# A change to a kernel

A Trainium2 kernel in raw Bass. Each change is traced through the code before it is run; then its result is given, and at the end why.

## The inputs

From the reference program:

~~~python
D_MODEL = 1024
BATCH = 1
SEQ = 512
DEPTH = 1
D_MIX = D_MODEL
D_LRU = D_MIX // 2
LRU_HEADS = 8
LRU_HEAD_DIM = D_LRU // LRU_HEADS
CONV_WIDTH = 4
LRU_C = 8.0
D_FOURIER = D_MIX - D_LRU
FOURIER_GROUPS = 4
FOURIER_GROUP_DIM = D_FOURIER // FOURIER_GROUPS
D_IN_PROJ = 2 * D_LRU + D_FOURIER
N_EXPERTS = 16
CAPACITY_FACTOR = 2
D_FF_EXPERT = 2 * D_MODEL
EPS = 1e-6
CHUNK = 64
LEFT_CHUNKS = 8
BAND_CHUNKS = LEFT_CHUNKS + 1
BAND = BAND_CHUNKS * CHUNK
N_HEADS = 8
HEAD_DIM = 64
ATTN_WIDTH = N_HEADS * HEAD_DIM
MAX_REL = 128
N_REL = CHUNK + MAX_REL
ATTN_SCALE = 1.0 / math.sqrt(HEAD_DIM)
NEG_INF = -1e30
SSM_WIDTH = 512
SSM_GROUP = 16
SSM_GROUPS = SSM_WIDTH // SSM_GROUP
SSM_STATE = 64
DT_MIN = 0.001
DT_MAX = 0.1
NORM_EPS = 1e-6
IN_COLS = 4 * ATTN_WIDTH + 2 * SSM_WIDTH + 2 * D_MODEL
SPLITS = list(np.cumsum([ATTN_WIDTH, ATTN_WIDTH, ATTN_WIDTH, ATTN_WIDTH, SSM_WIDTH, SSM_WIDTH, D_MODEL])[:])
_drawn_inputs = setup_inputs
def setup_inputs(seed=0):
    out = dict(first_inputs(seed))
    for name, value in second_inputs(seed + 1).items():
        if name != "x":
            out[name + "_2"] = value
    return out
def setup_inputs(seed=0):
    import zlib
    import numpy as np
    out = dict(_drawn_inputs(seed))
    spreads = {}
    factors = {'norm1_g': 3.136,
     'conv_b': 2.914,
     'lru_ba_f': 8.0,
     'lru_bx_f': 8.0,
     'lru_ba_b': 8.0,
     'lru_bx_b': 8.0,
     'norm2_g': 3.665,
     'normf_g': 2.712,
     'norm_gain_2': 8.0,
     'rel_bias_2': 8.0,
     'ssm_a_re_2': 64.0,
     'ssm_a_im_2': 64.0,
     'ssm_log_dt_2': 64.0,
     'ssm_b_re_2': 64.0,
     'ssm_b_im_2': 64.0,
     'ssm_c_re_2': 64.0,
     'ssm_c_im_2': 64.0,
     'b_glu_2': 53.947,
     'gate_bias_2': 40.359,
     'final_gain_2': 7.792}
    for name, (base, spread) in spreads.items():
        noise = np.random.default_rng([zlib.crc32(name.encode()), seed]).standard_normal(out[name].shape)
        drawn = base * np.exp(spread * noise) if base else spread * noise
        out[name] = __import__('jax').numpy.asarray(drawn.astype(out[name].dtype))
    for name, factor in factors.items():
        out[name] = (out[name] * factor).astype(out[name].dtype)
    return out
~~~

## The kernel

This version passes the check below. Parts that the changes do not touch are left out, as marked.

~~~python
from contextlib import ExitStack
import numpy as np
import concourse.bass as bass
from concourse import mybir
f32, f32r = mybir.dt.float32, mybir.dt.float32r
ALU = mybir.AluOpType
ACT = mybir.ActivationFunctionType
AX = mybir.AxisListType.X
P = 128
S = 512
D = 1024
TT = S // P
KT = D // P
# ... lines 14 to 41 left out
UNIT = 2048
RING = 12
RING2 = 3
B1_UNITS = 12
WIDE = 2 * UNIT
E_UNITS = 12
WIDE_RING = RING // 2
EARLY = 3
MOE_RING = WIDE_RING + EARLY
LENT, EXTRA = 5, 10
TURN = 3
FIRST = (0, 1, 3, 2, 4, 5)
# ... lines 54 to 57 left out
MOE_END = B1_UNITS + NE * E_UNITS
COLS = [("g1", KT), ("g2", KT), ("gb2", KT), ("conv_w", CONV * CT), ("conv_b", CT),
# ... lines 60 to 71 left out
class Jobs:
    def __init__(self, bank_full, unit_used):
        self.bank_full, self.unit_used = bank_full, unit_used
        self.uses, self.told, self.of, self.turn = [0] * 8, [0] * 8, {}, 0
    def add(self, name, bank=None, unit=None):
        if bank is None:
            bank = self.turn
            self.turn = (self.turn + 1) % 8
        if unit is None:
            self.told[bank] += 1
            end = (self.bank_full[bank], self.told[bank])
        else:
            end = (self.unit_used, unit + 1)
        self.of[name] = (bank, self.uses[bank], end)
        self.uses[bank] += 1
# ... lines 87 to 92 left out
def build(nc, x, cols_d, cst_d, wbd_d, w_in, dft_s, w_out, w_gate, w_up, w_down, gf_d, w_in2, relp,
          bc_d, w_glu, w_ao, w_so, w_out2, gfin_d, out, u_dram, y_dram, x_dram, l_dram):
    with ExitStack() as ctx:
# ... lines 96 to 111 left out
        ring = [area(f"ring{s}", s * UNIT, UNIT) for s in range(RING)]
        ring_r = [area_r(f"ring{s}_r", s * UNIT, UNIT) for s in range(RING)]
        wide = [area(f"wide{s}", s * WIDE, WIDE) for s in range(WIDE_RING)]
        xres = area("xres", RING * UNIT, TT, D)
# ... lines 116 to 120 left out
        hT_lo2 = area_r("hT_lo2", RING * UNIT, KT, S)
        extra = area("extra", ends["xres"], WIDE)
# ... lines 123 to 138 left out
        hi_b1 = ring_r[4:6] + [area_r(f"hi{i}", ends["conv"] + i * UNIT, UNIT) for i in range(2)]
        mix_hi = [hT_hi[:, g, :] for g in range(CT)] + [area_r(f"mix_hi{g}", 3 * UNIT + g * S, S) for g in range(CT)]
# ... lines 141 to 169 left out
        slot_x2 = area("slot_x2", 11 * UNIT, 512)
        chosenT = area_r("chosenT", ends["gsel"], S)
        slot_hi, slot_lo = (area_r(n, ends["th"] + i * 512, 512) for i, n in enumerate(("slot_hi", "slot_lo")))
        lent = area("lent", ends["xinT"], WIDE)
        assert ends["lent"] == ends["eo"]
        first_rows = area("first_rows", ends["gsel"], 512)
        early = [area(f"early{EARLY - 1}", ends["nrm"], WIDE)]
        early += [area(f"early{i}", ends["eo"] + i * WIDE, WIDE) for i in range(EARLY - 1)]
        xT = [area("xT_a", ends["mixT"], KT // 2, S), area("xT_b", ends["gt"], KT // 2, S)]
        qT = area("qT", 0 * UNIT, CT, S)
        kT = area("kT", 1 * UNIT, CT, S)
        v_s = area("v_s", 2 * UNIT, TT, LRU)
        zaT = area("zaT", 3 * UNIT, CT, S)
        zsT = area("zsT", 11 * UNIT, CT, S)
        gaT = area("gaT", 6 * UNIT, KT, S)
        assert ends["gaT"] <= RING * UNIT
        hi_b2 = [ring_r[s] for s in B2_HI]
        att_a = area("att_a", ends["xres"], 10 * P)
        att_b = area("att_b", ends["att_a"], 6 * P)
        att_c = area("att_c", 8 * UNIT, 4 * P)
        pT_b = area("pT_b", ends["att_c"], 10 * P)
        assert ends["pT_b"] <= 9 * UNIT
# ... lines 192 to 215 left out
        gfb = area("gfb", ends[f"early{EARLY - 2}"], D)
        prep = area("prep", ends["wext"], 24, GP)
        prot = area("prot", ends["prep"], 2, GP, NCH // 2)
        assert ends["gsT"] <= ends["toep"] and ends["prot"] <= ends["toep"]
        za_hi = area_r("za_hi", ends["pT"], CT, S)
        y_hi = area_r("y_hi", ends["za_hi"], CT, S)
        ga_hi = area_r("ga_hi", ends["pT"], KT, S)
        ys_hi = area_r("ys_hi", ends["bbd"], CT, S)
        za_lo, y_lo, ys_lo, ga_lo = (area_r(f"{n}_lo", ends[n] - w * S, w, S)
                                     for n, w in (("zaT", CT), ("qT", CT), ("kT", CT), ("gaT", KT)))
        assert ends["ga_hi"] <= ends["bbd"]
        yT = qT
        ysT = kT
        pTs = (pT, pT_b)
        ATT = [[(att_a, 0), (att_a, P), (att_a, 3 * P), (att_a, 6 * P)],
               [(att_c, 3 * P), (att_b, 4 * P), (att_c, 0), (att_b, 0)]]
        def att_tile(h, q):
            v, at = ATT[h % 2][q]
            return v[:, at:at + (q + 1) * P]
        bank = [ctx.enter_context(nc.psum_tensor(f"bank{b}", [P, 512], f32)) for b in range(8)]
        def sem(name):
            return ctx.enter_context(nc.semaphore(name))
# ... lines 238 to 243 stand in the diff
        x_saved, x_back = sem("x_saved"), sem("x_back")
        bank_full = [sem(f"bank_full{b}") for b in range(8)]
        bank_read = [sem(f"bank_read{b}") for b in range(8)]
        x_in = [sem(f"x_in{t}") for t in range(TT)]
        cols_in, cst_in, gf_in, rel_in = sem("cols_in"), sem("cst_in"), sem("gf_in"), sem("rel_in")
        bc_in, gfin_in = sem("bc_in"), sem("gfin_in")
        dve_step, act_step, pool_step = sem("dve_step"), sem("act_step"), sem("pool_step")
        square_sum, root_mean, normed = sem("square_sum"), sem("root_mean"), sem("normed")
        folded = sem("folded")
        pad_zero, halves, lam_ln, k_ready = (
            sem("pad_zero"), sem("halves"), sem("lam_ln"), sem("k_ready"))
        swap_in, decay_ready, gate_squared = sem("swap_in"), sem("decay_ready"), sem("gate_squared")
        conv_ready, acts_ready, m2_ready, root_ready, lru_done = (
            sem("conv_ready"), sem("acts_ready"), sem("m2_ready"), sem("root_ready"), sem("lru_done"))
        gelu_in, gelu_tanh, gt_free = sem("gelu_in"), sem("gelu_tanh"), sem("gt_free")
        soft_in, aff_ready, pos_ready = (
            sem("soft_in"), sem("aff_ready"), sem("pos_ready"))
        nearly, sel_ready, gsel_ready, tanh_ready, act_ready = (
            sem("nearly"), sem("sel_ready"), sem("gsel_ready"), sem("tanh_ready"), sem("act_ready"))
        u_out, u_in, y_out, y_in = sem("u_out"), sem("u_in"), sem("y_out"), sem("y_in")
        l_out, toep_in = sem("l_out"), sem("toep_in")
        prep_in, prep_exp, prep_sin, sin_arg = (
            sem("prep_in"), sem("prep_exp"), sem("prep_sin"), sem("sin_arg"))
        wext_ready, wc_ready, pw_ready, states_ready = (
            sem("wext_ready"), sem("wc_ready"), sem("pw_ready"), sem("states_ready"))
        bbd_ready, ygelu_in, ytanh, y_ready = (
            sem("bbd_ready"), sem("ygelu_in"), sem("ytanh"), sem("y_ready"))
        max_ready, exp_ready, prob_ready = sem("max_ready"), sem("exp_ready"), sem("prob_ready")
        th_ready, glu_ready, merged = sem("th_ready"), sem("glu_ready"), sem("merged")
        between, final_ready, stored = sem("between"), sem("final_ready"), sem("stored")
        x_sums, gained, gained_sums = sem("x_sums"), sem("gained"), sem("gained_sums")
        x_root = sem("x_root")
        gf_half_in, pairs_ready, slot_sums, slot_gained = (
            sem("gf_half_in"), sem("pairs_ready"), sem("slot_sums"), sem("slot_gained"))
        slot_root, slot_high, slot_low, slot_x2_ready, slot_x2_out = (
            sem("slot_root"), sem("slot_high"), sem("slot_low"), sem("slot_x2_ready"), sem("slot_x2_out"))
        down_rows = [sem(f"down_rows{i}") for i in range(2)]
        jobs = Jobs(bank_full, unit_used)
# ... lines 282 to 286 left out
        W_LRU, W_DFT = 5, 6
        jobs.turn = 0
        in_units = (0, 1, 2, 3, 4, 7)
        for what, n in order_b1:
            if what == "in":
                jobs.add(f"in{n}", unit=in_units[n // 2] if n % 2 else None)
            elif what == "four":
                for half in range(2):
                    jobs.add(f"four{n}_{half}")
            elif what == "lru":
                for i in range(4):
                    jobs.add(f"lru{n}_{i}", unit=W_LRU if (n, i) == (CT - 1, 3) else None)
            elif what == "mid":
# ... lines 300 to 302 left out
                jobs.add(f"cos{n}", unit=W_DFT if n == CT - 1 else None)
        for o in range(8):
            jobs.add(f"out{o}", unit=B1_UNITS - 1 if o == 7 else None)
        for t in range(TT):
            for h in range(2):
                jobs.add(f"xb{t}_{h}", jobs.bank(f"out{2 * t + h}"))
        jobs.add("logitT", jobs.bank("out0"))
        jobs.add("logits", jobs.bank("out1"))
        jobs.add("scoreT", 2)
        jobs.add("posT", 3)
        jobs.uses[0] += 2
        jobs.told[0] += 2
        moe_uses, moe_told = list(jobs.uses), list(jobs.told)
        EU = [3, 3, 2, 1, 1, 2, 2, 2]
        EF = [3, 2, 1, 1, 1, 2, 2, 1]
        SCATTER = (1, 2, 3, 4, 5, 6, 7, 0)
        LU = [0, 2, 1, 0, 0, 1, 3, 0]
        LF = [0, 1, 0, 0, 0, 1, 3, 1]
        LAST = NE - 1
        for b in range(8):
            jobs.uses[b] += LAST * EU[b] + LU[b]
            jobs.told[b] += LAST * EF[b] + LF[b]
        for k in range(KT):
# ... lines 326 to 337 stand in the diff
        SCORE_AT = {t: (b, sum((q + 1) * P for _, q in tiles[:n])) for b, tiles in enumerate(SCORE_TILES)
                    for n, t in enumerate(tiles)}
        for b in range(6):
            jobs.add(f"score0_{b}", b if b < 5 else 7)
        for n, name in enumerate(("st_re", "st_im")):
            jobs.add(f"{name}_0", 5 + n)
        for i in range(STEPS):
            odd, (one, other) = i % 2, ((6, 7), (7, 6))[i // 2 % 2]
            if i == HEADS:
                jobs.turn = 5
            for n in range(2):
                jobs.add(f"gate{2 * i + n}", ((5, one), (other, 5))[odd][n] if i < HEADS else None, M + 8 + i if n else None)
            if odd and i < HEADS:
                p = i // 2
                for a, b, at in ((0, 0, 0), (1, 0, 3), (0, 1, 1), (1, 1, 4), (0, 2, 2), (1, 2, other)):
                    jobs.add(f"probT{2 * p + a}_{b}", at)
                jobs.add(f"lags_{p}", one)
                jobs.add(f"pv{p}", other)
                if p + 1 < PAIRS:
                    for b in range(6):
                        jobs.add(f"score{p + 1}_{b}", b if b < 5 else one)
            if not odd and i <= HEADS:
                c = i // 2
# ... lines 361 to 379 left out
        def slot_of(unit):
            return unit % RING if unit < MOE_END else B2_SLOTS[unit - MOE_END]
        moe_ring = [wide[s] for s in FIRST] + early
        def place(n):
            return n - (n > LENT) - (n > EXTRA)
        before_in_ring = {place(n): n for n in range(4 * E_UNITS) if n not in (LENT, EXTRA)}
        last_of = {s: B1_UNITS + max(n for n in range(E_UNITS, NE * E_UNITS) if place(n) % MOE_RING == i)
                   for i, s in enumerate(FIRST)}
        loads_b1 = [sum(u % RING == s for u in range(B1_UNITS)) for s in range(RING)]
        def loaded(eng, unit):
            s = slot_of(unit)
# ... lines 391 to 395 left out
        def view(unit, inner):
            return ring[slot_of(unit)].rearrange("p (k n) -> p k n", n=inner)
        split_units = [*in_units[:5], W_DFT, in_units[5], *range(8, B1_UNITS), *range(M, M + 30)]
        split_tiles = [f"{n}{k}" for n, w in (("xT", KT), ("four", 2), ("mix", CT), ("lru", CT), ("yT", KT), ("za", CT), ("y", CT),
                                              ("ys", CT), ("ga", KT)) for k in (Y_ORDER if n == "yT" else range(w))]
        split_tiles = [h for t in split_tiles for h in ([t + "_0", t + "_1"] if t[:4] == "four" else [t])]
        split_tiles.insert(split_tiles.index("mix0"), "mid")
        in_sbuf = [t for t in split_tiles if t not in jobs.of]
        def hi_of(unit):
            if unit >= M:
                return hi_b2[(unit - M) % 2]
            if unit in in_units:
                return ring_r[RING - 2 + in_units.index(unit) % 2]
            return hi_dft if unit == W_DFT else hi_b1[unit - 8]
        def high_stands(eng, tile):
            eng.wait_ge(hi_ready, split_tiles.index(tile) + 1)
        def both_stand(eng, tile):
            if tile in jobs.of:
                was_read(eng, tile)
            else:
                eng.wait_ge(lo_ready, in_sbuf.index(tile) + 1)
# ... lines 417 to 420 left out
        def both(unit, inner):
            return view_r(hi_of(unit), inner), view_r(ring_r[slot_of(unit)], inner)
# ... lines 423 to 432 left out
        def _(sp):
            def load(unit, src, inner):
                s = slot_of(unit)
                if unit >= MOE_END:
                    v = unit - MOE_END
                    past = [k for k in range(v) if B2_SLOTS[k] == s]
                    last = MOE_END + past[-1] if past else last_of[s // 2]
                    sp.wait_ge(unit_used, last + 1)
                    if v == SLOT8_BACK:
                        sp.wait_ge(*jobs.end(f"pv{PAIRS - 1}"))
                elif unit >= RING:
                    sp.wait_ge(unit_used, unit - RING + 1)
                sp.dma_start(view(unit, inner), src).then_inc(ring_full[s], 16)
            for t in range(TT):
                sp.dma_start(xres[:, t, :], x[t * P:(t + 1) * P, :]).then_inc(x_in[t], 16)
            w_in_k = w_in.rearrange("(k p) n -> p k n", p=P)
            for i, c in enumerate((0, 1, 4, 5, 2, 3)):
                load(in_units[i], w_in_k[:, :, 256 * c:256 * c + 256], 256)
                if i == 1:
                    load(W_LRU, wbd_d.rearrange("p (k n) -> p k n", n=P), P)
            sp.dma_start(ring[W_DFT][:, 0:NDFT], dft_s).then_inc(ring_full[W_DFT], 16)
            w_out_m = w_out.rearrange("(m p) n -> p m n", p=P)
            for u, m in enumerate((4, 6, 0, 2)):
                if u >= 2:
# ... lines 457 to 462 stand in the diff
                    src = w[bass.ds(e, 1), 2 * j * P:(2 * j + 2) * P, :].rearrange("a (p i) n -> p (a i n)", i=2)
                else:
                    j = m - KT
                    src = w_down[bass.ds(e, 1), 4 * j * P:(4 * j + 4) * P, :].rearrange("a (p i) n -> p (a i n)", i=4)
                    if parts:
                        sp.dma_start(dst[:, 0:2 * D], src[:, 0:2 * D]).then_inc(down_rows[0], 16)
                        sp.dma_start(dst[:, 2 * D:3 * D], src[:, 2 * D:3 * D]).then_inc(down_rows[1], 16)
                        dst, src = dst[:, 3 * D:], src[:, 3 * D:]
# ... lines 471 to 477 stand in the diff
                    sp.wait_ge(*jobs.end("posT"))
                    load_expert(0, n, lent, lent_full)
                else:
                    if q < WIDE_RING:
                        sp.wait_ge(unit_used, (6, 9, 9, 7, 9, B1_UNITS - 1)[FIRST[q]] + 1)
                    elif q == WIDE_RING:
# ... lines 484 to 497 stand in the diff
                            sp.wait_ge(unit_used, i * (TURN * E_UNITS) + (B1_UNITS + n - MOE_RING + 1))
                        load_expert(i * TURN + (r + 1), m, moe_ring[q % MOE_RING], moe_full[q % MOE_RING],
                                    final and (r, m) == (TURN - 1, E_UNITS - 1))
            load_turn(0, first=True)
            with sp.Fori(1, NE // TURN - 1) as i:
                load_turn(i)
            load_turn(NE // TURN - 1, final=True)
            w2 = w_in2.rearrange("(k p) n -> p k n", p=P)
            order = [8, 9, 0, 1, 2, 3, 4, 5, 6, 7, 10, 11] + list(range(12, 20))
            for u, c in enumerate(order):
                load(MOE_END + u, w2[:, :, 256 * c:256 * c + 256], 256)
                if u == RING2 - 1:
                    for t in range(TT):
                        sp.wait_ge(between, t + 1)
                        sp.dma_start(x_dram[t * P:(t + 1) * P, :], added[:, t, :]).then_inc(x_saved, 16)
            sp.wait_ge(x_saved, 16 * TT)
            sp.wait_ge(slot_x2_out, 16)
            sp.wait_ge(*jobs.end(f"pv{PAIRS - 1}"))
            sp.dma_start(added, x_dram.rearrange("(t p) n -> p t n", p=P)).then_inc(x_back, 16)
            k_ao, k_glu, k_so = (w.rearrange("(k p) n -> p k n", p=P) for w in (w_ao, w_glu, w_so))
            for u, (k_w, c) in enumerate(((k_ao, 0), (k_glu, 512), (k_glu, 0), (k_ao, 512), (k_so, 0), (k_so, 512))):
                load(MOE_END + 20 + u, k_w[:, :, c:c + 512], 512)
            for i in range(4):
                load(MOE_END + 26 + i, w_out2.rearrange("(m p) n -> p m n", p=P)[:, 2 * i:2 * i + 2, :], D)
            for o in range(2 * TT):
                t, h = o // 2, slice(o % 2 * 512, o % 2 * 512 + 512)
                sp.wait_ge(final_ready, o + 1)
                sp.dma_start(out[t * P:(t + 1) * P, h], added[:, t, h]).then_inc(stored, 16)
            sp.wait_ge(stored, 16 * 2 * TT)
        @block.tensor
        def _(pe):
# ... lines 529 to 547 left out
            def split(unit):
                pe.wait_ge(w_lo, split_units.index(unit) + 1)
            def product(dst, a, b, first, last):
                pe.matmul(dst, a[0], b[1], start=first, stop=False)
                pe.matmul(dst, a[1], b[0], start=False, stop=False)
                return pe.matmul(dst, a[0], b[0], start=False, stop=last)
# ... lines 554 to 564 left out
            def top_first(unit, names, tiles, low, order):
                w_top, w_rest = both(unit, 256)
                pe.wait_ge(w_hi, split_units.index(unit) + 1)
# ... lines 568 to 604 left out
            def out_project(prefix, rows, unit0, ms, rows_ready, router=False):
                for u, m0 in enumerate(ms):
# ... lines 607 to 622 left out
                    if not tail:
                        last.then_inc(unit_used, 1)
            pe.wait_ge(cst_in, 16)
            transposes("xT", 0, nrm)
            for what, n in order_b1:
# ... lines 628 to 630 left out
                elif what == "in":
# ... lines 632 to 635 left out
                elif what == "four":
# ... lines 637 to 645 left out
                elif what == "mid":
# ... lines 647 to 651 left out
                elif what == "lru":
# ... lines 653 to 657 left out
                    for d in range(2):
                        one, two = start(f"lru{n}_{2 * d}"), start(f"lru{n}_{2 * d + 1}")
                        for a in range(2):
                            here, there = slice(64 * a, 64 * a + 64), slice(64 - 64 * a, 128 - 64 * a)
                            first = pe.matmul(one[here, :], wbd[here, 8 * d + n, here], conv[here, n, :],
# ... lines 663 to 665 left out
                        finish(f"lru{n}_{2 * d}", first)
                        finish(f"lru{n}_{2 * d + 1}", second)
                else:
# ... lines 669 to 674 left out
                    w = [v[:, 0:NDFT].rearrange("p (k n) -> p k n", n=HW) for v in (hi_dft, ring_r[W_DFT])]
# ... lines 676 to 713 left out
            def other_rows(*ks):
                for t in range(TT):
                    pe.wait_ge(normed, 2 * TT + t + 1)
                for k in ks:
                    b = start(f"yT{k}")
                    for t in range(TT):
                        pe.matmul(b[:, t * P:(t + 1) * P], turned_rows[:, t, k * P:(k + 1) * P], ident,
                                  is_transpose=True, start=(t == 0), stop=False)
            def gathered_transposes(rows=xg):
                for j in range(4):
                    last = pe.transpose(bank[0][:, j * P:(j + 1) * P],
                                        rows[:, 2 * P * (j // 2) + j % 2:2 * P * (j // 2 + 1):2], ident)
                last.then_inc(bank_full[0], 1)
            def expert(e, turn, r, final=False):
                first = turn is None
                def bank_free(b, n):
                    pe.wait_ge(bank_read[b], e * EU[b] + (moe_uses[b] + n))
                def arrived(m):
                    if first and m == EXTRA:
                        pe.wait_ge(extra_full, 16)
                        return extra
                    if first and m == LENT:
# ... lines 736 to 741 stand in the diff
                bank_free(0, 0 if first else -1)
                for b in range(1, 5):
                    bank_free(b, 0)
                for m in range(KT):
                    w = arrived(m).rearrange("p (i n) -> p i n", i=2)
                    for i in range(2):
                        k = 2 * (m // 2) + i
                        for q in range(4):
# ... lines 750 to 755 stand in the diff
                        bank_free(6, 0)
                        for t in range(TT):
                            last = pe.matmul(bank[6][:, 0:2], gsel[:, t, :, :].rearrange("p a b -> p (a b)"), aff[:, t, LAST:NE + 1],
                                             start=(t == 0), stop=(t == TT - 1))
                        last.then_inc(bank_full[6], 1)
                    if final and m == 3:
                        for b in (5, 6, 7, 0):
                            bank_free(b, 0)
                        gather(added, 7)
                    if final and m == 6:
                        other_rows(0)
                if not final:
                    pe.wait_ge(sel_ready, e + 2)
                    bank_free(0, 0)
                    gather()
                for b in range(2):
                    pe.wait_ge(act_ready, 2 * e + (b + 1))
                    bank_free(5 + b, b if final else 0)
                    for q in range(4):
                        last = pe.transpose(bank[5 + b][:, q * P:(q + 1) * P], act[:, b, q:4 * P:4], ident)
                    last.then_inc(bank_full[5 + b], 1)
                pe.wait_ge(gsel_ready, e + 1)
# ... lines 778 to 784 left out
                for j in range(4):
                    parts = final and j == 3
                    if not parts:
                        w = arrived(KT + j).rearrange("p (i n) -> p i n", i=4)
                    for i in range(4):
                        at = 64 * (j % 2)
                        if parts and i == 0:
                            pe.wait_ge(down_rows[0], 16)
                            w = moe_ring[place((r + 1) * E_UNITS + KT + j) % MOE_RING].rearrange("p (i n) -> p i n", i=4)
                        elif parts and i == 2:
                            pe.wait_ge(down_rows[1], 16)
                        elif parts and i == 3:
                            arrived(KT + j)
# ... lines 798 to 801 left out
                    last.then_inc(unit_used, 1)
                    if final and j == 0:
                        other_rows(5)
                if final:
# ... lines 806 to 813 left out
                    other_rows(3, 4)
                    other_rows(6)
                    for slots, ready, done in ((slot_hi, slot_high, False), (slot_lo, slot_low, True)):
                        pe.wait_ge(ready, 1)
                        for k in Y_ORDER:
                            n, c = 64 * (k // 4), (k % 4) * P
                            last = pe.matmul(bank[k][:, :], slots[n:n + 64, c:c + P], chosenT[n:n + 64, :],
                                             start=False, stop=done)
                            if done:
                                finish(f"yT{k}", last)
                    return
                bank_free(0, 1)
                gathered_transposes()
                bank_free(1, 2)
                bank_free(7, 1)
                for o, b in enumerate(SCATTER):
                    t, n = o // 2, o % 2
                    bank_free(b, EU[b] - 1)
                    pe.matmul(bank[b][:, :], gselT[64 * n:64 * n + 64, t, :], eo[64 * n:64 * n + 64, :],
                              start=True, stop=True).then_inc(bank_full[b], 1)
            pe.wait_ge(sel_ready, 1)
            pe.wait_ge(bank_read[0], moe_uses[0] - 2)
            gather()
# ... lines 837 to 842 stand in the diff
                    expert(i * TURN + (r + 1), i, r)
            for r in range(TURN):
                expert(TURNS * TURN + (r + 1), TURNS, r, r == TURN - 1)
            h_both = (hT_hi, hT_lo2)
            top_first(M, ("proj0", "proj1"), "yT", hT_lo2, Y_ORDER)
            for n in range(2, 12):
                unit = M + n // 2
                if n % 2 == 0:
                    split(unit)
                project(f"proj{n}", both(unit, 256), (n % 2) * P, h_both, KT)
            for u in range(2):
                split(M + 6 + u)
                w = both(M + 6 + u, 256)
                for t in range(TT):
                    b = start(f"v{u}_{t}")
                    for k in range(KT):
                        last = product(b[:, 0:256], [v[:, k, t * P:(t + 1) * P] for v in h_both],
                                       [v[:, k, :] for v in w], k == 0, k == KT - 1)
                    finish(f"v{u}_{t}", last)
            for n in range(4, 12):
                was_read(pe, f"proj{n}")
            for u in range(2):
                for t in range(TT):
# ... lines 866 to 968 left out
        def _(act_e):
# ... lines 970 to 976 left out
            def squares(n0, first=None):
                for t in range(TT):
                    if first is not None:
                        first(t)
# ... lines 981 to 986 left out
            def copy_out(name, dst, src=None):
                full(act_e, name)
                read(name, act_e.activation(dst, bank[jobs.bank(name)][:, :] if src is None else src, ACT.Copy))
            def weights_hi(unit):
                loaded(act_e, unit)
                if unit in (8, 9):
                    act_e.wait_ge(unit_used, unit - 3)
                elif unit == 10:
                    act_e.wait_ge(gt_free, CT)
                elif unit in in_units[2:]:
                    act_e.wait_ge(unit_used, in_units[in_units.index(unit) - 2] + 1)
                elif unit in (M, M + 1):
                    s = B2_HI[unit - M]
                    act_e.wait_ge(unit_used, last_of[s // 2] + 1)
                elif unit > M:
                    act_e.wait_ge(unit_used, unit - 1)
                act_e.activation(hi_of(unit), used(unit, ring[slot_of(unit)]), ACT.Copy).then_inc(w_hi, 1)
            def tile_hi(dst, src, **kw):
                act_e.activation(dst, src, ACT.Copy, **kw).then_inc(hi_ready, 1)
# ... lines 1006 to 1121 left out
            def expert(e, final=False):
# ... lines 1123 to 1137 left out
                act_e.wait_ge(unit_used, e * E_UNITS + (B1_UNITS + KT - 1))
# ... lines 1139 to 1149 left out
                if not final:
                    act_e.wait_ge(unit_used, e * E_UNITS + (B1_UNITS + E_UNITS))
# ... lines 1152 to 1161 left out
            scaled_hi("yT", "gb2", Y_ORDER)
# ... lines 1163 to 1171 left out
            def staged(c):
                name = f"proj{c}"
# ... lines 1174 to 1176 left out
            for n in range(12):
# ... lines 1178 to 1181 left out
                else:
                    copy_out(f"proj{n}", (qT if n < 8 else kT)[:, n % 4, :])
# ... lines 1184 to 1192 left out
            for i in range(STEPS):
# ... lines 1194 to 1200 left out
                for n in range(2):
                    name, g = f"gate{2 * i + n}", 2 * i + n
                    full(act_e, name)
                    src = bank[jobs.bank(name)][:, :]
                    if g < 2 * CT:
                        dst = (zaT if g < CT else zsT)[:, g % CT, :]
                        if g == CT:
                            act_e.wait_ge(slot_x2_out, 16)
                        act_e.activation(dst, src, ACT.Tanh, scale=0.5).then_inc(th_ready, 1)
                    else:
                        j = g - 2 * CT
                        dst = (gaT if j < KT else gsT)[:, j % KT, :]
                        if j == KT:
                            full(act_e, f"ssm{CT - 1}")
                        read(name, act_e.activation(dst, src, ACT.Tanh, scale=0.5, bias=hbias[:, 24 + j:25 + j]))
# ... lines 1216 to 1233 left out
                if i in (GELU_STEP, GELU_STEP + 1):
# ... lines 1235 to 1238 left out
                    for c in cs:
                        act_e.wait_ge(y_ready, c + 1)
                        tile_hi(y_hi[:, c, :], yT[:, c, :])
# ... lines 1242 to 1267 left out
        def _(pool):
# ... lines 1269 to 1291 left out
            pool.wait_ge(unit_used, B1_UNITS + WIDE_RING + EARLY)
# ... lines 1293 to 1316 left out
            pool.indirect_dma_start(x_dram.rearrange("t (a c) -> (t a) c", a=2),
                                    bass.IndirectOffsetOnAxis(ap=slot_row, axis=0), slot_x2, None).then_inc(slot_x2_out, 16)
            for h in range(HEADS):
                pool.dma_start(relb[:, h, :], bass.AP(tensor=relp.tensor, offset=h * (REL + P), ap=[[1, P], [1, REL]])
                               ).then_inc(rel_in, 16)
            for c in range(CT):
                was_read(pool, f"proj{c}")
# ... lines 1324 to 1328 left out
            def output_table(c):
# ... lines 1330 to 1339 left out
                for ts in (slice(0, T8), slice(T8, T8 + 1)):
# ... lines 1341 to 1348 left out
                    last = pool.tensor_tensor(wi, wi, sc, ALU.subtract)
# ... lines 1350 to 1354 left out
            for c in range(CT):
# ... lines 1356 to 1359 left out
                for t in range(T8):
                    pool.dma_start(toep[t * SG:(t + 1) * SG, :, :],
                                   bass.AP(tensor=l_dram.tensor, offset=c * P * row + t * SG,
# ... lines 1363 to 1372 left out
            pool.dma_start(yT, y_dram.rearrange("(c p) t j -> p c (t j)", p=P)).then_inc(y_in, 16)
# ... lines 1374 to 1383 left out
        def _(dve):
# ... lines 1385 to 1389 left out
            def tt(out_, a, b, op):
                return dve.tensor_tensor(out_, a, b, op)
            def stt(out_, a, s, b, op0, op1):
                return dve.scalar_tensor_tensor(out_, a, s, b, op0, op1)
            def normalise(n0, count0, dst, tiles=range(TT)):
                for t in tiles:
                    dve.wait_ge(root_mean, count0 + t + 1)
                    dve.tensor_scalar(dst[:, t, :], xres[:, t, :], stat[:, n0 + 4 + t:n0 + 5 + t], None,
                                      ALU.mult).then_inc(normed, 1)
            def weights_lo(unit):
                dve.wait_ge(w_hi, split_units.index(unit) + 1)
                tt(used(unit, ring_r[slot_of(unit)]), used(unit, ring[slot_of(unit)]), hi_of(unit),
                   ALU.subtract).then_inc(w_lo, 1)
            def tile_lo(tile, dst, src, hi):
                high_stands(dve, tile)
                tt(dst, src, hi, ALU.subtract).then_inc(lo_ready, 1)
            def scaled_lo(prefix, gain, ks, low):
                for k in ks:
                    if prefix == "xT" and k >= 3 * KT // 4:
                        full(dve, f"{prefix}{KT - 1}")
                    high_stands(dve, f"{prefix}{k}")
                    read(f"{prefix}{k}", stt(low[:, k, :], bank[k][:, :], col(gain, k), hT_hi[:, k, :], ALU.mult,
                                             ALU.subtract))
# ... lines 1413 to 1420 left out
            scaled_lo("xT", "g1", range(2), hT_lo)
            weights_lo(0)
            scaled_lo("xT", "g1", range(2, KT), hT_lo)
            weights_lo(1)
            dve.wait_ge(lam_ln, 1)
            link(dve.tensor_scalar(kpos, col("lam", 0, 2 * CT), 0.0, None, ALU.min))
            link(tt(kpos, kpos, kneg, ALU.subtract))
# ... lines 1428 to 1454 left out
            def folds():
# ... lines 1456 to 1461 left out
                tt(f[:, :, 1:HALF], f[:, :, 1:HALF], f[:, :, S - 1:HALF:-1], ALU.subtract).then_inc(folded, 1)
            def unfold(g):
# ... lines 1464 to 1466 left out
                tt(y[:, 0:HB], b[:, 0:HB], sin_part[:, g, :], ALU.subtract)
# ... lines 1468 to 1481 left out
            weights_lo(2)
            convolved(2)
            weights_lo(3)
# ... lines 1485 to 1487 left out
            weights_lo(4)
# ... lines 1489 to 1491 left out
            weights_lo(W_DFT)
            weights_lo(7)
            recurrence_inputs(2)
            for c in range(2):
                for part in range(2):
                    name = f"four{c}_{part}"
                    high_stands(dve, name)
                    read(name, tt(flat(four_lo[:, c, part, :, :]), bank[jobs.bank(name)][:, :],
                                  flat(four_hi[:, c, part, :, :]), ALU.subtract))
            high_stands(dve, "mid")
            read("mid", tt(flat(mid_lo[0:1, :, :]), bank[jobs.bank("mid")][0:1, :], flat(mid_hi[0:1, :, :]), ALU.subtract))
            recurrence_scans(2)
            weights_lo(8)
# ... lines 1505 to 1511 left out
            weights_lo(9)
            recurrence_scans(3)
            gelu_cubes()
            weights_lo(10)
# ... lines 1516 to 1525 left out
            weights_lo(11)
# ... lines 1527 to 1571 left out
            def select(e):
                return tt(sel, posT[:, :, bass.ds(e, 1)].to_broadcast([P, TT, CAP]),
                          slotrow.unsqueeze(1).to_broadcast([P, TT, CAP]), ALU.is_equal)
            def gated(e):
                return tt(gsel, sel.unsqueeze(2).to_broadcast([P, TT, 2, CAP]),
                          aff[:, :, bass.ds(e, 1)].unsqueeze(3).to_broadcast([P, TT, 2, CAP]), ALU.mult)
# ... lines 1578 to 1589 left out
            def slot_products(e, factor=0.5):
# ... lines 1591 to 1593 left out
                dve.wait_ge(unit_used, e * E_UNITS + (B1_UNITS + KT))
# ... lines 1595 to 1597 left out
            def expert(e, plain=False, first=False):
# ... lines 1599 to 1613 left out
                for o, b in enumerate(SCATTER):
# ... lines 1615 to 1617 left out
                    if first:
# ... lines 1619 to 1637 left out
                dve.tensor_scalar(r, r, stat[:, 36 + t:37 + t], stat[:, 40 + t:41 + t], ALU.mult, ALU.mult).then_inc(normed, 1)
            last_full(7, 0)
            for t in range(TT):
                dve.wait_ge(x_root, t + 1)
                stt(added[:, t, :], added[:, t, :], stat[:, 28 + t:29 + t], gfb, ALU.mult, ALU.mult).then_inc(between, 1)
            dve.wait_ge(gsel_ready, NE)
            for n in range(2):
                last = tt(paired[:, 64 * n:64 * n + 64], ident[:, 0:64], ident[:, 64:128], ALU.add)
            last.then_inc(pairs_ready, 1)
            last_full(6, 0)
            dve.tensor_scalar(stat[:, 46:47], bank[6][:, 0:1], 0.5, None, ALU.mult)
            tt(slot_row, bank[6][:, 1:2], col("half"), ALU.add).then_inc(bank_read[6], 1)
            dve.wait_ge(bank_read[6], LAST * EU[6] + moe_uses[6] + 1)
            slot_products(LAST, stat[:, 46:47])
            dve.wait_ge(gf_half_in, 32)
            dve.wait_ge(unit_used, MOE_END)
            tt(th[:, 0, :], bank[7][:, :], gf_half, ALU.mult).then_inc(slot_gained, 1)
            dve.wait_ge(slot_gained, 1)
            dve.scalar_tensor_tensor(th[:, 1, :], th[:, 0, :], 1.0 / D, th[:, 0, :], ALU.mult, ALU.mult,
                                     accum_out=stat[:, 45:46]).then_inc(slot_gained, 1)
            last_full(6, 2)
            link(dve.tensor_scalar(stat[:, 48:49], bank[6][:, 0:1], EPS, None, ALU.add))
            stt(stat[:, 49:50], stat[:, 48:49], EPS, bank[6][:, 1:2], ALU.mult, ALU.add).then_inc(bank_read[6], 1)
# ... lines 1661 to 1668 stand in the diff
            def p(n):
                return prep[:, n, :]
            def cmul(dst, a, b, s):
                tt(s[0], a[0], b[0], ALU.mult)
                tt(s[1], a[1], b[1], ALU.mult)
                tt(s[2], a[0], b[1], ALU.mult)
                link(tt(s[3], a[1], b[0], ALU.mult))
                tt(dst[0], s[0], s[1], ALU.subtract)
                link(tt(dst[1], s[2], s[3], ALU.add))
            dve.wait_ge(between, TT)
            dve.memset(flat(prep), 0.0).then_inc(prep_in, 1)
            dve.wait_ge(prep_exp, 1)
            tt(p(1), col("a_re", 0, GP), p(0), ALU.mult)
            link(tt(p(2), col("a_im", 0, GP), p(0), ALU.mult))
            link(dve.tensor_scalar(p(5), p(2), 1 / TWO_PI, ROUND, ALU.mult, ALU.add))
            dve.tensor_scalar(p(5), p(5), -ROUND, None, ALU.add).then_inc(prep_in, 1)
            dve.wait_ge(prep_in, 2)
            link(stt(p(8), p(5), -PI_HI, p(2), ALU.mult, ALU.add))
            link(stt(p(8), p(5), -PI_MID, p(8), ALU.mult, ALU.add))
            link(stt(p(5), p(5), -PI_LO, p(8), ALU.mult, ALU.add))
            dve.tensor_scalar(p(5), p(5), -3.1415925, 3.1415925, ALU.max, ALU.min).then_inc(sin_arg, 1)
            dve.wait_ge(prep_exp, 3)
            dve.wait_ge(prep_sin, 2)
# ... lines 1692 to 1707 left out
            link(tt(p(15), p(15), p(16), ALU.subtract))
# ... lines 1709 to 1711 left out
            weights_lo(M + 2)
# ... lines 1713 to 1724 left out
            weights_lo(M + 3)
# ... lines 1726 to 1729 left out
            weights_lo(M + 4)
# ... lines 1731 to 1735 left out
            while n < NCH:
# ... lines 1737 to 1742 left out
                link(tt(rotc[:, :, hi], s0, s1, ALU.subtract))
# ... lines 1744 to 1747 left out
                if n == NCH // 2:
                    weights_lo(M + 5)
# ... lines 1750 to 1756 left out
            def input_table(c):
# ... lines 1758 to 1766 left out
                link(tt(wr, wr, s, ALU.subtract))
# ... lines 1768 to 1770 left out
            def states(c):
# ... lines 1772 to 1785 left out
                link(tt(t2, t2, t3, ALU.subtract))
# ... lines 1787 to 1793 left out
                for a in range(2):
                    q = slice(64 * a, 64 * a + 64)
                    last = tt(hbd[q, 0, :, a, 1:NCH], t0[q, :, 0:NCH - 1], t2[q, :, 0:NCH - 1], ALU.subtract)
# ... lines 1797 to 1812 left out
            weights_lo(M + 6)
            input_table(0)
            weights_lo(M + 7)
            weights_lo(M + 8)
            dve.wait_ge(rel_in, 16 * HEADS)
            link(dve.memset(relb[0:CHUNK, :, 0:CHUNK], -1e30))
            def gelu_end(c):
                dve.wait_ge(ytanh, c + 1)
                stt(yT[:, c, :], tmp[:, c % 2, :], 1.0, yT[:, c, :], ALU.add, ALU.mult).then_inc(y_ready, 1)
                dve.wait_ge(y_ready, c + 1)
            def scores_out(p, a):
                h = 2 * p + a
                for q in range(TT):
                    b, at = SCORE_AT[a, q]
                    name, nk, dst = f"score{p}_{b}", (q + 1) * P, att_tile(a, q)
                    full(dve, name)
                    src = bank[jobs.bank(name)][:, at:at + nk]
                    near = min(nk, REL)
                    if nk > near:
                        dve.tensor_scalar(dst[:, 0:nk - near], src[:, 0:nk - near], SCALE, col("rb_far", h),
                                          ALU.mult, ALU.add)
                    moved = stt(dst[:, nk - near:nk], src[:, nk - near:nk], SCALE,
# ... lines 1835 to 1840 left out
                    dve.tensor_reduce(top_of(a, q), dst, AX, ALU.max, negate=True).then_inc(max_ready, 1)
# ... lines 1842 to 1847 left out
            for i in range(STEPS):
# ... lines 1849 to 1861 left out
                weights_lo(M + 9 + i)
# ... lines 1863 to 1865 left out
                for n in range(2):
                    g = 2 * i + n
                    if g < 2 * CT:
                        name = f"gate{g}"
                        dst = (zaT if g < CT else zsT)[:, g % CT, :]
                        dve.wait_ge(th_ready, g + 1)
                        read(name, stt(dst, dst, 1.0, bank[jobs.bank(name)][:, :], ALU.add, ALU.mult))
# ... lines 1873 to 1878 left out
                if i in (GELU_STEP, GELU_STEP + 1):
                    cs = range(2 * (i - GELU_STEP), 2 * (i - GELU_STEP) + 2)
                    for c in cs:
                        y, s = yT[:, c, :], tmp[:, c % 2, :]
# ... lines 1883 to 1888 left out
                    for c in cs:
                        tile_lo(f"y{c}", y_lo[:, c, :], yT[:, c, :], y_hi[:, c, :])
# ... lines 1891 to 1895 left out
            weights_lo(M + 21)
            for d in range(4):
                attention_out(d)
            weights_lo(M + 22)
            weights_lo(M + 23)
# ... lines 1901 to 1913 left out
            weights_lo(M + 24)
            for d in range(4, KT):
                attention_out(d)
            weights_lo(M + 25)
            for d in range(KT):
                if d == 4:
                    weights_lo(M + 26)
# ... lines 1921 to 1930 left out
            for u in range(27, 30):
                weights_lo(M + u)
# ... lines 1933 to 1950 left out
def lay_out(i):
# ... lines 1952 to 1962 left out
    parts = {
        "g1": tiles(f["norm1_g"]), "g2": tiles(f["norm2_g"]), "gb2": tiles(f["norm_gain_2"][0]),
# ... lines 1965 to 1992 left out
    return {
        "x": f["x"][0], "cols": cols, "cst": cst, "wbd": bd.reshape(P, -1), "w_in": f["w_in"], "dft_s": dft_s,
        "w_out": f["w_out"], "w_gate": f["w_gate"], "w_up": f["w_up"], "w_down": f["w_down"],
# ... lines 1996 to 2017 left out
~~~

## The check

Each version is built for the chip and then run in the instruction-level simulator with its race detector on. The run must end, and the outputs must be finite and agree with the reference within bounds. A version can fail by a data race, a semaphore race, a deadlock, NaN or inf, wrong values, a read of memory that it has not written, or a refusal by the build. The simulator fills memory that was never written with NaN and refuses most reads of bytes that still belong to an earlier tile. The race detector takes semaphore waits and drains, with what follows from them, as order. Queue order serves between TensorE's matmuls and transposes, except in the row-tile case below; on another engine it does not order a compute instruction's write after an earlier compute instruction's read, whatever the distance. It also counts as data races, when nothing orders them, two engines on one PSUM bank and 32-partition quadrant, reads included; two matmuls from different row tiles of one tiling mode into one bank and quadrant; and two Pool instructions in which different Q7 cores both read or both write the same 16 partitions, the cores being counted from each operand's start partition. A wait on an engine's compute instruction covers its earlier compute instructions. Most reads of SBUF or PSUM bytes last written under another tensor's name are refused, padding included.

## Change 1, to the kernel above

~~~diff
--- before.py
+++ after.py
@@ -238,6 +238,8 @@
         ring_full = [sem(f"ring_full{s}") for s in range(RING)]
         moe_full = [sem(f"moe_full{s}") for s in range(MOE_RING)]
         extra_full, lent_full = sem("extra_full"), sem("lent_full")
+        half_used = [sem(f"half_used{i}") for i in range(2)]
+        half_full = [sem(f"half_full{i}") for i in range(2)]
         unit_used = sem("unit_used")
         w_hi, w_lo = sem("w_hi"), sem("w_lo")
         hi_ready, lo_ready = sem("hi_ready"), sem("lo_ready")
@@ -326,12 +328,11 @@
             jobs.add(f"yT{k}", k)
         Y_ORDER = (0, 4, 1, 5, 2, 6, 3, 7)
         M = MOE_END
-        jobs.turn = 0
         for n in range(12):
-            jobs.add(f"proj{n}", unit=M + n // 2 if n % 2 else None)
+            jobs.add(f"proj{n}", Y_ORDER[n % 8], unit=M + n // 2 if n % 2 else None)
         for u in range(2):
             for t in range(TT):
-                jobs.add(f"v{u}_{t}", unit=M + 6 + u if t == TT - 1 else None)
+                jobs.add(f"v{u}_{t}", Y_ORDER[(4 + TT * u + t) % 8], unit=M + 6 + u if t == TT - 1 else None)
         GELU_STEP = 2 * CT + 2
         STEPS = 12
         SCORE_TILES = [((0, 3),), ((1, 3),), ((0, 2), (0, 0)), ((1, 2), (1, 0)), ((0, 1),), ((1, 1),)]
@@ -457,6 +458,17 @@
                     sp.wait_ge(unit_used, in_units[2 + u] + 1)
                 load(8 + u, w_out_m[:, m:m + 2, :], D)
             sp.wait_ge(unit_used, 8)
+            def load_halves(e, m, dst, arrived, i):
+                if m < KT:
+                    w, j = (w_gate, w_up)[m % 2], m // 2
+                    src = w[bass.ds(e, 1), 2 * j * P:(2 * j + 2) * P, :].rearrange("a (p i) n -> p (a i n)", i=2)
+                else:
+                    j = m - KT
+                    src = w_down[bass.ds(e, 1), 4 * j * P:(4 * j + 4) * P, :].rearrange("a (p i) n -> p (a i n)", i=4)
+                sp.wait_ge(half_used[i], 1)
+                sp.dma_start(dst[:, 0:UNIT], src[:, 0:UNIT]).then_inc(half_full[i], 16)
+                sp.wait_ge(unit_used, B1_UNITS + i + 1)
+                sp.dma_start(dst[:, UNIT:WIDE], src[:, UNIT:WIDE]).then_inc(arrived, 16)
             def load_expert(e, m, dst, arrived, parts=False):
                 if m < KT:
                     w, j = (w_gate, w_up)[m % 2], m // 2
@@ -471,7 +483,9 @@
                 sp.dma_start(dst, src).then_inc(arrived, 16)
             for n in [n for n in range(E_UNITS - 1) if n not in (LENT, EXTRA)] + [EXTRA, LENT, E_UNITS - 1]:
                 q = place(n)
-                if n == EXTRA:
+                if n == E_UNITS - 1:
+                    load_halves(0, n, moe_ring[0], moe_full[0], 0)
+                elif n == EXTRA:
                     sp.wait_ge(square_sum, 2 * TT)
                     load_expert(0, n, extra, extra_full)
                 elif n == LENT:
@@ -484,14 +498,15 @@
                         sp.wait_ge(unit_used, B1_UNITS)
                     elif q == WIDE_RING + 1:
                         sp.wait_ge(*jobs.end("logitT"))
-                    elif q >= MOE_RING:
-                        sp.wait_ge(unit_used, B1_UNITS + before_in_ring[q - MOE_RING] + 1)
                     load_expert(0, n, moe_ring[q % MOE_RING], moe_full[q % MOE_RING])
             def load_turn(i, first=False, final=False):
                 for r in range(TURN):
                     for m in range(E_UNITS):
                         n = (r + 1) * E_UNITS + m
                         q = place(n)
+                        if first and q == MOE_RING + 1:
+                            load_halves(r + 1, m, moe_ring[1], moe_full[1], 1)
+                            continue
                         if first:
                             sp.wait_ge(unit_used, B1_UNITS + before_in_ring[q - MOE_RING] + 1)
                         else:
@@ -736,6 +751,8 @@
                         pe.wait_ge(lent_full, 16)
                         return lent
                     n = place(m if first else (r + 1) * E_UNITS + m)
+                    if first and n == MOE_RING:
+                        pe.wait_ge(half_full[0], 16)
                     loads = 16 * (n // MOE_RING + 1)
                     pe.wait_ge(moe_full[n % MOE_RING], loads if first else turn * (16 * TURN * E_UNITS // MOE_RING) + loads)
                     return moe_ring[n % MOE_RING]
@@ -750,6 +767,8 @@
                             o = 64 * (q % 2)
                             last = pe.matmul(bank[1 + 2 * (m % 2) + q // 2][o:o + 64, :], xinT[:, k, :],
                                              w[:, i, q * 512:(q + 1) * 512], start=(k == 0), stop=(k == KT - 1))
+                        if first and m < 2 and i == 0:
+                            last.then_inc(half_used[m], 1)
                     last.then_inc(unit_used, 1)
                     if final and m == 2:
                         pe.wait_ge(gsel_ready, e + 1)
@@ -837,6 +856,7 @@
             pe.wait_ge(bank_read[0], moe_uses[0] - 1)
             gathered_transposes(first_rows)
             expert(0, None, 0)
+            pe.wait_ge(half_full[1], 16)
             TURNS = NE // TURN - 1
             with pe.Fori(0, TURNS) as i:
                 for r in range(TURN):
@@ -1661,8 +1681,13 @@
             dve.wait_ge(slot_high, 1)
             dve.wait_ge(slot_gained, 1)
             stt(slot_lo, th[:, 0, :], stat[:, 50:51], slot_hi, ALU.mult, ALU.subtract).then_inc(slot_low, 1)
-            weights_lo(M)
-            scaled_lo("yT", "gb2", Y_ORDER, hT_lo2)
+            dve.wait_ge(w_hi, split_units.index(M) + 1)
+            halves_of = [tuple(v[:, i * UNIT // 2:(i + 1) * UNIT // 2] for v in (ring_r[slot_of(M)], ring[slot_of(M)], hi_of(M)))
+                         for i in range(2)]
+            tt(*halves_of[0], ALU.subtract)
+            scaled_lo("yT", "gb2", Y_ORDER[:2], hT_lo2)
+            tt(*halves_of[1], ALU.subtract).then_inc(w_lo, 1)
+            scaled_lo("yT", "gb2", Y_ORDER[2:], hT_lo2)
             dve.wait_ge(slot_root, 2)
             dve.tensor_scalar(slot_x2, th[:, 0, :], stat[:, 51:52], None, ALU.mult).then_inc(slot_x2_ready, 1)
             weights_lo(M + 1)
~~~

### Trace

1. The hunks in order.
 - Semaphores: adds `half_used[0..1]` and `half_full[0..1]`.
 - Jobs: drops `jobs.turn = 0`; `proj{n}` and `v{u}_{t}` get explicit banks through `Y_ORDER`.
 - SP: new `load_halves`, filling one wide slot by two DMAs of 2048 columns each.
 - SP, expert 0: n = 11 goes through `load_halves`; the `q >= MOE_RING` branch goes.
 - SP, `load_turn(0, first=True)`: q = 10 goes through `load_halves`.
 - PE: `arrived` waits `half_full[0]` for ring index 9; `half_used[m]` is incremented after i = 0 for m = 0, 1; `half_full[1]` is waited before the `Fori`.
 - DVE: `weights_lo(M)` becomes two half subtractions with two `yT` low tiles between them.

2. Which loads change. `place(n)` with LENT 5 and EXTRA 10 gives 0..4 to 0..4, 6 to 5, 7 to 6, 8 to 7, 9 to 8, 11 to 9, 12 to 10. MOE_RING is 6 + 3 = 9. The SP list is 0-4, 6-9, 10, 5, 11. Does the removed `elif q >= MOE_RING` serve any other n? Only n = 11 has q = 9 in the final branch, since 10 is taken by the EXTRA branch. The new first test `if n == E_UNITS - 1` catches exactly it. In the first turn, q = 10 happens only for n = 12, that is r = 0, m = 0. No other load loses its wait.

3. The sources and slots. For n = 11: m = 11, j = 3, `w_down[0, 1536:2048]`, viewed as 128 partitions by 4 × 1024 = 4096 columns. The destination is `moe_ring[0]`, formerly `moe_ring[9 % 9]`. For n = 12: m = 0, `w_gate[1, 0:256]`, 2 × 2048 = 4096 columns, into `moe_ring[1]`; 10 % 9 = 1. The expert number r + 1 = 1 equals the former `i * TURN + (r + 1)` at i = 0. The slices 0:2048 and 2048:4096 cover the slot without gap or overlap. The form `src[:, a:b]` on this view is the one `load_expert` uses with `parts`. Values and bytes are as before.

4. May the first half be overwritten when `half_used[0]` is 1? In expert 0, m = 0, `w` is `arrived(0).rearrange("p (i n) -> p i n", i=2)`, so `w[:, 0, :]` is columns 0 to 2047, which is `dst[:, 0:UNIT]`. The increment stands on the q = 3 matmul of i = 0, the last reader of that half. The later i = 1 matmuls read 2048 to 4095 only. The Trainium skill's TensorE page says that matmuls complete in program order, and the increment is on the matmul itself, so all four reads are covered. m = 1 is the same with `moe_ring[1]`, since place(1) = 1. In the later use of these slots `first` is false or m is not below 2, so each `half_used` rises once.

5. The second half. `load_halves` waits `unit_used` at B1_UNITS + i + 1: 13 for i = 0, 14 for i = 1. The former waits were `before_in_ring[0] + 1` = 1 and `before_in_ring[1] + 1` = 2 over 12, hence 13 and 14. Identical. The earlier DMA into the slot is also ordered: PE waits `moe_full[0]` at 16 before the matmul that raises `half_used[0]`.

6. Arrival in expert 0. For m = 11, n = 9 = MOE_RING, so PE waits `half_full[0]` at 16, then `moe_full[0]` at 16 × (9 // 9 + 1) = 32. The increments are 16 from n = 0 and 16 from the second half. Could the second half's completion stand in for the first? Not by filling its count: each has its own semaphore, which matches the DMA page's warning that DMAs in flight sharing one semaphore may fill its count.

7. Arrival in expert 1. For m = 0 in turn 0, n = 10, slot 1, `moe_full[1]` must reach 32: 16 from n = 1 and 16 from the second half. The first half is covered by `pe.wait_ge(half_full[1], 16)` placed before the `Fori`, ahead of expert 1. It is executed once and needs no per-turn count. The per-turn totals stay 64 per slot, because only one of the two DMAs increments `moe_full`.

8. Next reuse. Slot 0 is loaded again at q = 18, waiting `unit_used` at 12 + before_in_ring[9] + 1 = 24, after PE used n = 11. Slot 1 at q = 19 waits 12 + 12 + 1 = 25, after PE used n = 12. PE had waited both halves by then, so writes over the half loads are ordered.

9. Can SP stall? It waits `half_used[0]` after issuing EXTRA and LENT, which expert 0 needs at m = 10 and m = 5. PE needs units 0 and 1 for the two increments, and both were issued earlier. Next SP waits 13, `half_used[1]`, 14, then 15 for n = 13. Each is an earlier PE event. m = 11 is issued before those last three waits. No cycle forms.

10. Banks. `Y_ORDER` is assigned above the loop. proj0..7 take 0, 4, 1, 5, 2, 6, 3, 7; proj8..11 take 0, 4, 1, 5; v0 takes indices 4..7, banks 2, 6, 3, 7; v1 takes 0, 4, 1, 5. Each bank is reused eight jobs later, as in round robin. `jobs.add` counts `uses` and `told` for the chosen bank, and the PE's `start` and the readers take the bank by name. The end `unit` stays on odd n and on t = 3.

11. Does losing `jobs.turn = 0` shift later jobs? The printed score, state, lags, probT and pv jobs name banks; gates name banks until i = HEADS, where `jobs.turn = 5` is set. The jobs in the omitted part of that loop are not visible, and the verdict does not assume a fault there.

12. Bank clash at the start: proj1 now follows yT4 on bank 4 instead of yT1 on bank 1. DVE's `read` of yT4 is the second low tile, so the bank frees early. DVE needs nothing from proj1 to reach it. After `yT`, all eight banks pass through counted `bank_read`, so a PSUM conflict is held off by the name lookup.

13. DVE halves. `halves_of` yields (ring_r, ring, hi) slices of columns 0:1024 and 1024:2048, and `tt` writes the first as second minus third, as `weights_lo` does. All are SBUF fp32 or f32r of equal shape. The second half still reads `ring` bytes that the first half did not rewrite. The initial wait on `w_hi` for M covers ACT's complete copy. `w_lo` is raised once, by the second subtraction; a wait on it covers the first, so `w_lo` counts for later units do not move.

14. Could PE use the low weights after the first two low tiles, before the second half? The omitted body of `top_first` holds that wait. In the first block DVE runs two `xT` low tiles, then `weights_lo(0)`, then the other six: the same interleaving. Its printed visible part waits `w_hi` for the top part only. No printed line infers `w_lo` from an early yT tile.

15. The two early yT low tiles: `scaled_lo` waits `high_stands`, so ACT's high copy and the bank fill precede. It writes `hT_lo2`, disjoint from the ring slots. Splitting `Y_ORDER` into [:2] and [2:] covers all eight tiles once, and DVE waits on no PE step between.

16. Weighing. The riskiest access is the first-half DMA over `moe_ring[0]` while PE still works on the second half of m = 0; the `last.then_inc(half_used[m], 1)` after the i = 0 matmuls closes it, and `half_full` closes the arrival. The remaining doubt lies in omitted code around `top_first` and the job table. The forecast is that the version passes.

Verdict before the run: it passes the check (chance of passing: 87 in 100).

### Result

The version passed the check. It also gave the right result on a Trainium2 chip.

## Why change 1 passed

A near version failed with a data race:

~~~text
RaceCondition: Single-core race (core 0)
WRITE(wide0_73) without proper synchronization with prior op WRITE(wide0_73) that updates half_full0 to 16, but this WRITE only waited on half_full0 >= 0. Both are SDMA packets (numbered per (queue, engine) ring, over the whole run, in the order their producers registered them): prior is packets on HWDGE queue of SP (qSPDynamicHW) engines 0,1,2,3,4,5,6,7,8,9,10,11,12,13,14,15 (#25 on engine 0); current is packets on HWDGE queue of SP (qSPDynamicHW) engines 0,1,2,3,4,5,6,7,8,9,10,11,12,13,14,15 (#28 on engine 0): same ring (engine 0), but no packet from #25 up to (not including) #28 carries DMB [cut]
[cut]
~~~

From that version to this one:

~~~diff
--- before.py
+++ after.py
@@ -484,5 +484,5 @@
             for n in [n for n in range(E_UNITS - 1) if n not in (LENT, EXTRA)] + [EXTRA, LENT, E_UNITS - 1]:
                 q = place(n)
-                if q == MOE_RING:
+                if n == E_UNITS - 1:
                     load_halves(0, n, moe_ring[0], moe_full[0], 0)
                 elif n == EXTRA:
~~~

The easiest place to break is the choice of which load takes `load_halves`. `place(10)` is 10 - 1 = 9 and `place(11)` is 11 - 1 - 1 = 9, so `EXTRA` and the last unit share q = 9. Here `if n == E_UNITS - 1` selects only n = 11, and `elif n == EXTRA` still sends n = 10 to `extra`.

The near version tested `q == MOE_RING` first, so n = 10 also entered `load_halves` with `moe_ring[0]`, which is `wide[0]`. Both calls find `half_used[0]` at 1, so two first-half DMAs write the same columns with no wait on `half_full[0]` between them. That is the message: a write of wide0 against a prior write that raises `half_full0` to 16. Packets #25 and #28 fit first half, second half, LENT, first half again (likely; the message does not name the source lines). The misrouted load would also leave `extra_full` without its DMA while PE waits for 16 (not run).

The deciding rule is on the Trainium skill's DMA page, and in the message: one queue does not order two DMAs' writes; a completion wait does. In this version the slot's earlier load is ordered through `moe_full[0]`, the i = 0 matmuls and `half_used[0]`.

The trace in hindsight. The forecast was right. Step 2 decided it: n = 11 alone meets the new test and "10 is taken by the EXTRA branch"; step 6 adds that m = 10 also has place 9. Steps 4 and 5 close the overwrite. Step 14's "the same interleaving" is false: the xT block puts two tiles before the whole `weights_lo(0)`, while the yT block puts a half subtraction before its two tiles; only the place of the `w_lo` increment matches. Steps 11, 12 and 14 rested partly on left-out lines (the rest of the job table, `start`, `top_first`); the pass settles those doubts for the check, and the correct chip run shows the right result there.

To carry over. When a special load is selected by a computed ring position, list every unit that maps to that position, including units diverted to other buffers; on SP's queue, two DMAs that write the same bytes need a completion wait between them, direct or through other engines; the two halves of one `load_halves` call need none, since their columns do not overlap.
